# A change to a kernel

A Trainium2 kernel in Tile. Each change is traced through the code before it is run; then its result is given, and at the end why.

## The inputs

From the reference program:

~~~python
D_MODEL = 1024
BATCH = 1
SEQ = 1024
DEPTH = 1
ATT_HEADS = 8
ATT_KV_HEADS = 2
ATT_HEAD_DIM = 64
ATT_GROUP = ATT_HEADS // ATT_KV_HEADS
ATT_Q_DIM = ATT_HEADS * ATT_HEAD_DIM
ATT_KV_DIM = ATT_KV_HEADS * ATT_HEAD_DIM
WINDOW = 128
ATT_BLOCK = 128
ROPE_DIM = ATT_HEAD_DIM // 4
ROPE_THETA = 500000.0
GLA_HEADS = 4
GLA_KEY_DIM = D_MODEL // 2
GLA_VAL_DIM = D_MODEL
GLA_DK = GLA_KEY_DIM // GLA_HEADS
GLA_DV = GLA_VAL_DIM // GLA_HEADS
GLA_GATE_RANK = 16
GLA_GATE_NORM = 16.0
GLA_CHUNK = 64
N_EXPERTS = 16
EXPERT_FF = D_MODEL
CAPACITY_FACTOR = 2
PLE_DIM = 256
EPS = 1e-6
IN_SIZES = (ATT_Q_DIM, ATT_KV_DIM, ATT_KV_DIM,
            GLA_KEY_DIM, GLA_KEY_DIM, GLA_VAL_DIM, GLA_VAL_DIM,
            GLA_GATE_RANK, GLA_GATE_RANK, D_MODEL, D_MODEL)
IN_DIM = ATT_Q_DIM + 2 * ATT_KV_DIM + 2 * GLA_KEY_DIM + 2 * GLA_VAL_DIM + 2 * GLA_GATE_RANK + 2 * D_MODEL
kernel_name = "hybrid_swa_gla_ecmoe_block"
_drawn_inputs = setup_inputs
def setup_inputs(seed: int = 0) -> dict:
    key = jax.random.key(seed)
    ks = jax.random.split(key, 32)
    f32 = jnp.float32
    L, D = DEPTH, D_MODEL
    def w(k, shape, fan_in):
        return jax.random.normal(k, shape, f32) * (fan_in ** -0.5)
    def gain(k, shape):
        return 1.0 + 0.1 * jax.random.normal(k, shape, f32)
    x = jax.random.normal(ks[0], (BATCH, SEQ, D), f32)
    p = jax.random.normal(ks[1], (L, BATCH, SEQ, PLE_DIM), f32)
    offsets = jax.random.randint(ks[2], (BATCH, 1), 0, 1024, dtype=jnp.int32)
    positions = jnp.arange(SEQ, dtype=jnp.int32)[None, :] + offsets
    return {
        "x": x,
        "p": p,
        "positions": positions,
        "norm_mix": gain(ks[3], (L, D)),
        "w_in": w(ks[4], (L, D, IN_DIM), D),
        "gla_gate_up_fwd": w(ks[5], (L, GLA_GATE_RANK, GLA_KEY_DIM), GLA_GATE_RANK),
        "gla_gate_bias_fwd": 1.0 + 0.5 * jax.random.normal(ks[6], (L, GLA_KEY_DIM), f32),
        "gla_gate_up_bwd": w(ks[7], (L, GLA_GATE_RANK, GLA_KEY_DIM), GLA_GATE_RANK),
        "gla_gate_bias_bwd": 1.0 + 0.5 * jax.random.normal(ks[8], (L, GLA_KEY_DIM), f32),
        "attn_sink": 0.5 * jax.random.normal(ks[9], (L, ATT_HEADS), f32),
        "gla_norm": gain(ks[10], (L, GLA_VAL_DIM)),
        "w_branch_attn": w(ks[11], (L, ATT_Q_DIM, D), ATT_Q_DIM),
        "w_branch_gla": w(ks[12], (L, GLA_VAL_DIM, D), GLA_VAL_DIM),
        "w_out": w(ks[13], (L, D, D), D),
        "norm_ffn": gain(ks[14], (L, D)),
        "w_router": w(ks[15], (L, D, N_EXPERTS), D),
        "w_exp_gate": w(ks[16], (L, N_EXPERTS, D, EXPERT_FF), D),
        "w_exp_up": w(ks[17], (L, N_EXPERTS, D, EXPERT_FF), D),
        "w_exp_down": w(ks[18], (L, N_EXPERTS, EXPERT_FF, D), EXPERT_FF),
        "norm_ple": gain(ks[19], (L, D)),
        "w_ple_gate": w(ks[20], (L, D, D), D),
        "w_ple": w(ks[21], (L, PLE_DIM, D), PLE_DIM),
        "norm_final": gain(ks[22], (D,)),
    }
def setup_inputs(seed=0):
    import zlib
    import numpy as np
    out = dict(_drawn_inputs(seed))
    spreads = {}
    factors = {'attn_sink': 8.0, 'norm_ple': 3.221}
    for name, (base, spread) in spreads.items():
        noise = np.random.default_rng([zlib.crc32(name.encode()), seed]).standard_normal(out[name].shape)
        drawn = base * np.exp(spread * noise) if base else spread * noise
        out[name] = __import__('jax').numpy.asarray(drawn.astype(out[name].dtype))
    for name, factor in factors.items():
        out[name] = (out[name] * factor).astype(out[name].dtype)
    return out
~~~

## The kernel

This version passes the check below. Parts that the changes do not touch are left out, as marked.

~~~python
import math
from contextlib import ExitStack, contextmanager
from functools import partial
import concourse.bass as bass
import concourse.tile as tile
from concourse import mybir
from concourse._compat import with_exitstack
F32 = mybir.dt.float32
F32R = mybir.dt.float32r
BF16 = mybir.dt.bfloat16
I32 = mybir.dt.int32
U8 = mybir.dt.uint8
# ... lines 13 to 16 left out
X = mybir.AxisListType.X
T = 1024
NT = 8
D = 1024
KC = 8
# ... lines 22 to 26 left out
SIZE = {F32: 4, F32R: 4, I32: 4, BF16: 2, U8: 1}
class Lines:
    def __init__(self, pool, behind=0):
        self.pool, self.behind = pool, behind
    def tile(self, shape, dt, behind=0, **kw):
        n = math.prod(shape[1:])
        if self.behind:
            at = behind // SIZE[dt]
            t = self.pool.tile([shape[0], n + self.behind // SIZE[dt]], dt, **kw)[:, at:at + n]
            return self.shaped(t, shape)
        per = 128 // SIZE[dt]
        if n % per == 0:
            return self.pool.tile(shape, dt, **kw)
        return self.shaped(self.pool.tile([shape[0], -(-n // per) * per], dt, **kw)[:, 0:n], shape)
# ... lines 41 to 46 left out
def lines(pool, behind=0):
    with pool as p:
        yield Lines(p, behind)
# ... lines 50 to 56 left out
):
# ... lines 58 to 64 left out
    def pool(name, bufs=1, side=None, space=None, behind=0):
        kw = {}
        if side:
            kw["side"] = side
        if space is not None:
            kw["space"] = space
        if space != DRAM:
            kw["reuse_waits"] = "tile"
        made = tc.tile_pool(name=name, bufs=bufs, **kw)
        return made if space is not None or name == "small" else lines(made, behind)
    ctx.enter_context(tc.tile_pool(name="edge", bufs=1, side="right")).tile([128, 24], F32, name="edge")
    const = ctx.enter_context(pool("const"))
    small = ctx.enter_context(pool("small", bufs=3))
    ctx.enter_context(tc.tile_pool(name="edge_small", bufs=1)).tile([128, EDGE_SMALL], F32, name="edge_small")
    dram = ctx.enter_context(pool("dram", space=DRAM))
    ps = ctx.enter_context(pool("ps", bufs=2, space=PSUM))
    wraw = ctx.enter_context(pool("wraw", bufs=2))
    BUFS = {"mm": 2, "tr": 2, "a": 2, "b": 2}
    def bank(tag="mm"):
        return ps.tile([128, 512], F32, tag=tag, name="ps_" + tag, bufs=BUFS[tag])
    def bcast_row(ap1d, n):
        return bass.AP(tensor=ap1d.tensor, offset=ap1d.offset, ap=[[0, 128], [1, n]])
    in_order, behind = [False], [None]
    def on_pe(ins):
        if in_order[0]:
            if behind[0] is not None:
                tc.add_manual_dep(ins.ins, behind[0].name,
                                  mybir.DependencyInfo(mybir.DependencyClass.NoSync, mybir.DependencyReason.DATA),
                                  reason="program order")
            behind[0] = ins.ins
        return ins
    def matmul(*args, **kw):
        return on_pe(nc.tensor.matmul(*args, **kw))
    def turn(*args):
        return on_pe(nc.tensor.transpose(*args))
    def split(hi, lo, src, eng=nc.vector):
        return nc.scalar.copy(hi, src), eng.tensor_sub(lo, src, hi)
# ... lines 102 to 105 left out
    def rstd_of(ssum, n, n_col=1, sp=None, eng=nc.vector):
        sp = sp or small
        shape = [128, n_col]
        v = sp.tile(shape, F32, name=f"rs_v{n_col}")
        eng.tensor_scalar(v, ssum, 1.0 / n, EPS, op0=ALU.mult, op1=ALU.add)
# ... lines 111 to 113 left out
        eng.tensor_scalar(y.bitcast(I32), t.bitcast(I32), -1.0, float(0x5F3759DF), op0=ALU.mult, op1=ALU.add)
        for c in (-3.0, -12.0, None):
# ... lines 116 to 120 left out
            if c is not None:
                eng.scalar_tensor_tensor(y, t, c, y, op0=ALU.add, op1=ALU.mult)
            else:
                eng.tensor_scalar(t, t, -0.5 / 4096, 1.5 / 16, op0=ALU.mult, op1=ALU.add)
                eng.tensor_mul(y, y, t)
        return y
    ident = const.tile([128, 128], F32, name="ident")
    nc.gpsimd.memset(ident, 1.0)
    nc.gpsimd.affine_select(ident, ident, pattern=[[1, 128]], compare_op=ALU.is_equal,
# ... lines 130 to 135 left out
    aT_h = aT_pool.tile([128, KC, T], F32R, name="aT_h")
    aT_l = aT_pool.tile([128, KC, T], F32R, name="aT_l")
    sinkb = const.tile([128, 8], F32, name="sinkb")
    cols = const.tile([128, 40], F32, name="cols")
    gnorm, nfcol, plcol, posc = cols[:, 0:8], cols[:, 16:24], cols[:, 24:32], cols[:, 32:40]
# ... lines 141 to 143 left out
    def small_constants(tmpc, after, behind):
# ... lines 145 to 149 left out
        nc.scalar.dma_start(sinkb, bcast_row(sink, 8))
# ... lines 151 to 153 left out
        pt = bank("a")
        turn(pt[:, 0:32], gst, ident[0:32, 0:32])
        turn(pt[:, 32:40], posf, ident[0:8, 0:8])
        nc.vector.tensor_copy(cols, pt[:, 0:40])
# ... lines 158 to 160 left out
        with tc.issue_after(behind):
            nc.vector.tensor_copy(identb, ident)
            nc.vector.tensor_scalar(bmask, jp, 0.0, None, op0=ALU.is_lt)
            nc.vector.tensor_scalar(tri, jp, 0.0, None, op0=ALU.is_ge)
            nc.vector.tensor_scalar(nsink, sinkb, -1.0, None, op0=ALU.mult)
    cosT = const.tile([128, 8, 8], F32, name="cosT")
    sinT = const.tile([128, 8, 8], F32, name="sinT")
    iot = const.tile([128, 128], BF16, name="iot")
    nc.gpsimd.iota(iot, pattern=[[1, 128]], base=1, channel_multiplier=0, allow_small_or_imprecise_dtypes=True)
    tok = const.tile([128, NT, 2], BF16, name="tok")
    nc.gpsimd.iota(tok[:, :, 0], pattern=[[128, NT]], base=0, channel_multiplier=0, allow_small_or_imprecise_dtypes=True)
    nc.gpsimd.iota(tok[:, :, 1], pattern=[[0, NT]], base=0, channel_multiplier=1, allow_small_or_imprecise_dtypes=True)
    posT = const.tile([128, NT, NE], BF16, name="posT")
    TOK = 192
    whl = ctx.enter_context(pool("whl", bufs=4, behind=256))
    def piece(loads, kc=KC, n=256, hl=None, cuts=1, eng=nc.vector, behind=0):
        raw = wraw.tile([128, kc, n], F32, tag="raw", name="raw")
        h, l = [(hl or whl).tile([128, kc, n], F32R, tag=x if hl else "hi", name=x, behind=behind)
                for x in ("wh", "wl")]
        for i in range(cuts):
            ks = slice(i * kc // cuts, (i + 1) * kc // cuts)
            for c0, ap in loads:
                nc.sync.dma_start(raw[:, ks, c0:c0 + ap.shape[1]], ap.rearrange("(c p) n -> p c n", p=128)[:, ks])
        for i in range(cuts):
            ks = slice(i * kc // cuts, (i + 1) * kc // cuts)
            split(h[:, ks], l[:, ks], raw[:, ks], eng[i] if type(eng) is tuple else eng)
        return h, l
    def proj_tok(ps_ap, w, t, c0, n):
        tt = slice(t * 128, (t + 1) * 128)
# ... lines 190 to 201 stand in the diff
    sg_d = dram.tile([2, D, T], F32, name="sg_d")
    m1_d = dram.tile([D, T], F32, name="m1_d")
    oT_d = dram.tile([D, T], F32, name="oT_d")
    b_d = dram.tile([4, 4, 128, 512], F32, name="b_d")
# ... lines 206 to 219 stand in the diff
                    nc.gpsimd.dma_start(sg_d[g, r0:r0 + 128, half * 512:half * 512 + 512], s1)
            if type(sg) is not list:
                nc.gpsimd.dma_start(sg_d[g, r0:r0 + 128].rearrange("p (h t) -> p h t", h=2), sg)
    sB = ExitStack()
    qtp = sB.enter_context(pool("qtp", bufs=NT))
    atA = sB.enter_context(pool("atA", bufs=2))
    gp = sB.enter_context(pool("gp"))
    new_sg = lambda: gp.tile([128, 2, 512], F32, tag="sgr", name="sgr", bufs=2)
    kT_h = atA.tile([128, 2, T], F32R, name="kT_h", bufs=1)
    kT_l = atA.tile([128, T], F32R, name="kT_l", bufs=1)
    va = atA.tile([128, NT, 128], F32, name="va", bufs=1)
    identb = atA.tile([128, 128], BF16, name="identb", bufs=1)
    amask = atA.tile([128, 2, 128], BF16, name="amask", bufs=1)
    nc.gpsimd.memset(amask, 0.0)
    nc.gpsimd.affine_select(amask[:, 0], amask[:, 0], pattern=[[1, 128]], compare_op=ALU.is_ge,
                            fill=-1e30, base=0, channel_multiplier=-1)
    nc.gpsimd.affine_select(amask[:, 1], amask[:, 1], pattern=[[-1, 128]], compare_op=ALU.is_ge,
                            fill=-1e30, base=0, channel_multiplier=1)
    nsink = atA.tile([128, 8], F32, name="nsink", bufs=1)
    def rope(dst, t, nh, pre):
        v = dst.rearrange("p (h d) -> p h d", d=64)
        t1, t2 = v[:, :, 0:8], v[:, :, 8:16]
        cs = cosT[:, t].unsqueeze(1).to_broadcast([128, nh, 8])
        sn = sinT[:, t].unsqueeze(1).to_broadcast([128, nh, 8])
        tm = [atA.tile([128, nh, 8], F32, name=f"{pre}{i}", bufs=1) for i in range(4)]
        nc.vector.tensor_tensor(tm[0], t1, cs, op=ALU.mult)
        nc.vector.tensor_tensor(tm[1], t2, sn, op=ALU.mult)
        nc.vector.tensor_tensor(tm[2], t2, cs, op=ALU.mult)
# ... lines 248 to 250 left out
    def kv_tile(t):
        pq = bank("mm")
        proj_tok(pq[:, 0:256], w_kv, t, 0, 256)
        nc.vector.tensor_copy(va[:, t], pq[:, 128:256])
        kt = atA.tile([128, 128], F32, name="kt", bufs=1)
        nc.scalar.copy(kt, pq[:, 0:128])
        rope(kt, t, 2, "rk")
        return kt
    def k_turned(t, kt):
        pt = bank("a")
        tt = slice(t * 128, (t + 1) * 128)
        turn(pt[:, 0:128], kt, ident)
        for g in range(2):
            r, o = [slice(i * 64, i * 64 + 64) for i in (g, 1 - g)]
            nc.scalar.copy(kT_h[r, g, tt], pt[r, 0:128])
            nc.gpsimd.tensor_copy(kT_h[o, g, tt], kT_h[r, g, tt])
            nc.vector.tensor_sub(kT_l[r, tt], pt[r, 0:128], kT_h[r, g, tt])
    qts, qT, w_q = [], {}, []
    def q_proj(t):
        qt = qtp.tile([128, 512], F32, name="qt")
        pq = bank("b")
        for g in range(2):
            proj_tok(pq[:, g * 256:(g + 1) * 256], w_q[g], t, 0, 256)
        nc.scalar.copy(qt.rearrange("p (c g d) -> p g c d", g=2, d=64),
                       pq.rearrange("p (g c d) -> p g c d", g=2, d=64))
        rope(qt, t, 8, "rq")
        qts.append(qt)
    with pool("wqp", behind=256) as wqp, pool("pro", bufs=2) as pro, pool("pro1") as pro1:
        nmix = gp.tile([128, D], F32, tag="sgr", name="nmix", bufs=2)
        ss = pro1.tile([128, NT], F32, name="ssx")
        xts = []
        def load_x(t):
            xt = pro.tile([128, D], F32, name="xt", bufs=4)
            nc.sync.dma_start(xt, x[t * 128:(t + 1) * 128])
            xts.append(xt)
        load_x(0)
        nc.sync.dma_start(nmix, bcast_row(norm_mix, D))
        w_kv = piece([(0, w_in[:, C_KA:C_KA + 256])], cuts=2, eng=(nc.vector, nc.gpsimd), behind=TOK)
        load_x(1)
        w_q.append(piece([(0, w_in[:, 0:256])], cuts=2, behind=TOK))
        load_x(2)
        w_q.append(piece([(0, w_in[:, 256:512])], hl=wqp, cuts=2, behind=64))
        load_x(3)
        rs = {}
        def norm_tile(t):
            if t + 4 < NT:
                load_x(t + 4)
            if t in (0, 1, 2, 4, 6):
                grp = range(t, t + (2 if t > 1 else 1))
                for u in grp:
                    junk = pro.tile([128, D], F32, name="a")
                    nc.scalar.activation(junk, xts[u], AF.Square, accum_out=ss[:, u:u + 1])
# ... lines 303 to 308 left out
            else:
                for cs, eng in ((slice(0, 512), nc.vector), (slice(512, D), nc.gpsimd)):
                    eng.tensor_mul(a[:, cs], xts[t][:, cs], nmix[:, cs])
                diag = pro1.tile([128, 128], F32, name="diag")
                made = nc.vector.tensor_scalar(diag, ident, rs[t], None, op0=ALU.mult)
            for g in range(2):
                pt = bank("tr")
                for c in range(4):
                    o, i = slice(c * 128, (c + 1) * 128), slice((g * 4 + c) * 128, (g * 4 + c + 1) * 128)
                    if t:
                        turn(pt[:, o], a[:, i], ident)
# ... lines 320 to 322 left out
                turned = split(aT_h[sl], aT_l[sl], pt.rearrange("p (c t) -> p c t", c=4))[1]
# ... lines 324 to 327 left out
        def rotary():
# ... lines 329 to 336 left out
            nc.vector.tensor_scalar(nrd, ang, 1.0 / (2 * math.pi), MAGIC, op0=ALU.mult, op1=ALU.add)
            nc.vector.tensor_scalar(nrd, nrd, -MAGIC, None, op0=ALU.add)
            for c in (C1, C2, C3):
                nc.vector.scalar_tensor_tensor(ang, nrd, -c, ang, op0=ALU.mult, op1=ALU.add)
            nc.vector.tensor_scalar(ang, ang, 3.1415925, -3.1415925, op0=ALU.min, op1=ALU.max)
            nc.scalar.activation(sinT, ang, AF.Sin)
            nc.scalar.activation(cosT, ang, AF.Sin, scale=0.5)
            nc.vector.tensor_mul(cosT, cosT, cosT)
            nc.vector.tensor_scalar(cosT, cosT, -2.0, 1.0, op0=ALU.mult, op1=ALU.add)
# ... lines 346 to 360 left out
    def z_proj():
        with pool("zw") as zw:
            wz = zw.tile([128, KC, 32], F32, name="wz")
            nc.scalar.dma_start(wz, w_in[:, C_Z:C_Z + 32].rearrange("(c p) n -> p c n", p=128))
            wzp = zw.tile([128, KC, 64], F32R, name="wzp")
            split(wzp[:, :, 0:32], wzp[:, :, 32:64], wz)
            nc.gpsimd.memset(zT[96:128].bitcast(F32), 1.0)
            for half in range(2):
                hs = slice(half * 512, half * 512 + 512)
                pz = bank()
                for k in range(KC):
                    if k:
                        matmul(pz[0:32], wzp[:, k, 0:32], aT_l[:, k, hs], start=False, stop=False)
                    matmul(pz[0:64], wzp[:, k], aT_h[:, k, hs], start=k == 0, stop=k == KC - 1)
                    if k == 0:
                        matmul(pz[0:32], wzp[:, k, 0:32], aT_l[:, k, hs], start=False, stop=False)
                z2 = zw.tile([32, 512], F32, name="z2", bufs=2)
                nc.scalar.copy(z2, pz[32:64])
                z = zw.tile([32, 512], F32, name="z", bufs=2)
                nc.vector.tensor_add(z, z2, pz[0:32])
                nc.scalar.copy(zT[0:32, hs], z)
                nc.gpsimd.tensor_copy(zT[32:64, hs], zT[0:32, hs])
                nc.vector.tensor_sub(zT[64:96, hs], z, zT[0:32, hs])
            U0 = zw.tile([128, 2, 512], F32, name="U0")
            nc.gpsimd.memset(U0, 0.0)
            for d, (up, bias) in enumerate(((up_f, bias_f), (up_b, bias_b))):
                for b in range(3):
                    nc.scalar.dma_start(U0[b * 32 + d * 16:b * 32 + d * 16 + 16, d], up)
                for b in range(2):
                    nc.scalar.dma_start(U0[96 + b:97 + b, d], bias.unsqueeze(0))
            nc.scalar.copy(U, U0)
# ... lines 392 to 398 left out
            nc.vector.tensor_scalar(him, lowm, -1.0, 1.0, op0=ALU.mult, op1=ALU.add)
            nc.vector.tensor_copy(U[32:64], ul[32:64])
            nc.vector.tensor_scalar(ul[96:128], ul[96:128], lowm[96:128], None, op0=ALU.mult)
            nc.vector.scalar_tensor_tensor(U[96:128], U[96:128].bitcast(F32), him[96:128], ul[96:128],
                                           op0=ALU.mult, op1=ALU.add)
    gate_proj(0, 0, new_sg)
    z_proj()
    with pool("lp") as lp:
        one = lp.tile([128, 128], F32, name="one")
        nc.gpsimd.memset(one, 1.0)
        for h in range(4):
            if h:
                gate_proj(0, h, new_sg)
            lt = lp.tile([128, 4, 512], F32, name="lt", bufs=2)
            lm = lp.tile([128, 4, 512], F32, name="lm", bufs=2)
            for u in (3, 2, 1, 0):
                pp = bank("a")
# ... lines 416 to 420 left out
            nc.scalar.activation(lt, lt, AF.Exp, scale=-1.0)
            nc.scalar.activation(lt, lt, AF.Ln, bias=1.0)
            mid = small.tile([128, 4, 2, 2], F32, name="mid")
            for u in (3, 2, 1, 0):
                nc.vector.tensor_sub(lt[:, u], lm[:, u], lt[:, u])
                for c in range(4):
                    ls = slice(c * 128, c * 128 + 128)
                    a, b = lm[:, u, ls], lt[:, u, ls]
                    if c >= 2:
                        a, b = a[:, ::-1], b[:, ::-1]
                    nc.vector.tensor_tensor_scan(a, one, b, 0.0, op0=ALU.mult, op1=ALU.add)
                bc = lm[:, u].rearrange("p (c l) -> p c l", l=128)
                md = mid[:, u].rearrange("p d c -> p (d c)")
                nc.vector.tensor_copy(md, bc[:, :, 63])
                nc.gpsimd.tensor_tensor(bc, bc, md.unsqueeze(2).to_broadcast([128, 4, 128]), op=ALU.subtract)
                nc.gpsimd.dma_start(b_d[h, u], lm[:, u])
            nc.scalar.activation(em[:, h].rearrange("p d (u c) -> p d u c", c=2),
                                 mid.rearrange("p u d c -> p d u c"), AF.Exp, scale=1.0 / 16)
    sU.close()
    ap2 = sB.enter_context(pool("at2", bufs=2))
    def q_tile(t):
        pt = bank("tr")
        for c in range(4):
            turn(pt[:, c * 128:(c + 1) * 128], qts[t][:, c * 128:(c + 1) * 128], ident)
        qhl = ap2.tile([128, 2, 4, 128], F32R, name="qT")
        pt = pt.rearrange("p (c t) -> p c t", c=4)
        for g in range(2):
            r, o = [slice(i * 64, i * 64 + 64) for i in (g, 1 - g)]
            nc.scalar.copy(qhl[r, g], pt[r])
# ... lines 450 to 490 stand in the diff
            rd = small.tile([128, 2, 2], F32, name="rd")
            nc.vector.tensor_add(rd, den, es)
            nc.vector.reciprocal(rd, rd)
            for g in range(2):
# ... lines 495 to 553 stand in the diff
    g2 = sC.enter_context(pool("g2"))
    gnh = g2.tile([128, 8], F32, name="gnh")
    nc.vector.tensor_scalar(gnh, gnorm, 0.5, None, op0=ALU.mult)
    def gla_head(h):
        hc = slice(h * 128, (h + 1) * 128)
        w_v = piece([(0, w_in[:, C_VG + h * 256:C_VG + (h + 1) * 256])], behind=TOK)
        v_h = g2.tile([128, NT, 256], F32R, name="v_h")
        v_l = g1.tile([128, NT, 256], F32R, name="v_l")
        for u in range(4):
            pv = bank().rearrange("p (a n) -> p a n", a=2)
            for a in range(2):
                proj_tok(pv[:, a], w_v, 2 * (3 - u) + a, 0, 256)
            tt = slice(2 * (3 - u), 2 * (3 - u) + 2)
            split(v_h[:, tt], v_l[:, tt], pv)
        w_qk = piece([(0, w_in[:, C_QG + h * 128:C_QG + (h + 1) * 128]),
                      (128, w_in[:, C_KG + h * 128:C_KG + (h + 1) * 128])])
        egm = g2.tile([128, 2, 8], F32, name="egm", bufs=2)
        Q = {}
        def half_qk(half):
            qr = g1.tile([128, 512], F32, name="qr")
            kr = g1.tile([128, 512], F32, name="kr")
            pq = bank()
            proj_T(pq, w_qk, half, 0)
            nc.scalar.mul(qr, pq, 128.0 ** -0.5)
            pk = bank()
            proj_T(pk, w_qk, half, 128)
            nc.scalar.copy(kr, pk)
            return qr, kr
        def quarter(u, qr, kr):
# ... lines 583 to 588 left out
            nc.scalar.activation(ep, bd, AF.Exp, scale=1.0 / 16)
            nc.scalar.activation(en, bd, AF.Exp, scale=-1.0 / 16)
            cs = slice(2 * u, 2 * u + 2)
            epc = ep.rearrange("p d (c l) -> p d c l", l=128)
            nc.vector.tensor_copy(egm[:, 0, cs], epc[:, 0, :, 127])
            nc.vector.tensor_copy(egm[:, 1, cs], epc[:, 1, :, 0])
# ... lines 595 to 598 left out
            split(qf[0], qf[1], ep[:, 0])
            split(qb[0], qb[1], ep[:, 1])
            pt = bank("tr")
            for i in range(4):
                turn(pt[:, i * 128:(i + 1) * 128],
                                    en.rearrange("p d l -> p (d l)")[:, i * 128:(i + 1) * 128], ident)
# ... lines 605 to 607 left out
            split(ktk[0], ktk[1], pt4)
# ... lines 609 to 611 left out
        def state(prev, f, kv):
# ... lines 613 to 615 left out
            else:
                nc.vector.scalar_tensor_tensor(w, prev[0], prev[1], kv, op0=ALU.mult, op1=ALU.add)
# ... lines 618 to 631 left out
        def intra(u):
            ensure(u)
            _, _, ep, en, _ = Q[u]
            pa = bank("a").rearrange("p (d c l) -> p d c l", d=2, c=2)
# ... lines 636 to 640 left out
            nc.scalar.copy(am, pa[:, 0])
# ... lines 642 to 645 left out
            split(amh, aml, am)
            AM[u] = amh, aml
        intra(3)
        for u in (3, 2, 1, 0):
            qf, qb, _, _, ktk = Q[u]
            amh, aml = AM[u]
            po = bank("b").rearrange("p (a n) -> p a n", a=2)
            for j in (1, 0):
# ... lines 654 to 656 left out
                pk = bank("a").rearrange("p (d n) -> p d n", d=2)
                if n > 0:
                    mm3(pk[:, 1], ktk[0][:, 1, j], ktk[1][:, 1, j], v_h[:, n], v_l[:, n], True, True)
                    ensure((n - 1) // 2)
                    f = small.tile([128, 1], F32, name="fb")
                    nc.vector.tensor_mul(f, egm[:, 1, n:n + 1], em[:, h, 1, n - 1:n])
                    st, sp = state(st, f, pk[:, 1])
                if n < 7:
                    mm3(pk[:, 0], ktk[0][:, 0, j], ktk[1][:, 0, j], v_h[:, n], v_l[:, n], True, True)
                    nc.scalar.copy(kvf[:, n], pk[:, 0])
                if j == 0 and u:
                    intra(u - 1)
                mm3(po[:, j], amh[:, j], aml[:, j], v_h[:, n], v_l[:, n], True, old is None)
                if old is not None:
                    mm3(po[:, j], qb[0][:, ls], qb[1][:, ls], old[0], old[1], False, True)
            nc.scalar.copy(oa[:, 2 * u:2 * u + 2], po)
        w_r = piece([(0, w_in[:, C_RG + h * 256:C_RG + (h + 1) * 256])])
        w_g = gate_piece(1, 3) if h == 3 else None
        st, sp = None, None
        for n in range(1, 8):
            f = small.tile([128, 1], F32, name="ff")
            nc.vector.tensor_mul(f, egm[:, 0, n - 1:n], em[:, h, 0, n:n + 1])
            st, sp = state(st, f, kvf[:, n - 1])
            po = bank("b")
            qf = Q[n // 2][0]
            ls = slice((n % 2) * 128, (n % 2) * 128 + 128)
            mm3(po[:, 0:256], qf[0][:, ls], qf[1][:, ls], sp[0], sp[1], True, True)
            nc.vector.tensor_add(oa[:, n], po[:, 0:256], oa[:, n])
        rT = g2.tile([128, 2, T], F32, name="rT")
        for c in range(2):
            for half in range(2):
                pr = bank()
                proj_T(pr, w_r, half, c * 128)
                th = g2.tile([128, 512], F32, name="th")
                nc.scalar.activation(th, pr, AF.Tanh, scale=0.5)
                nc.vector.scalar_tensor_tensor(rT[:, c, half * 512:half * 512 + 512], th, 1.0, pr,
                                               op0=ALU.add, op1=ALU.mult)
        dst = rT if h < 3 else wraw.tile([128, 2, T], F32, tag="raw", name="raw")
        ss = small.tile([128, NT], F32, name="ss8")
        for n in range(NT):
            jk = g2.tile([128, 256], F32, tag="am", name="jk")
            nc.scalar.activation(jk, oa[:, n], AF.Square, accum_out=ss[:, n:n + 1])
# ... lines 699 to 701 left out
        for c in range(2):
            for half in range(2):
                pt = bank("tr")
                for i in range(4):
                    turn(pt[:, i * 128:(i + 1) * 128],
                                        oa[:, half * 4 + i, c * 128:(c + 1) * 128], ident)
                hs = slice(half * 512, half * 512 + 512)
                nc.vector.scalar_tensor_tensor(dst[:, c, hs], pt, gnh[:, 2 * h + c:2 * h + c + 1], rT[:, c, hs],
# ... lines 710 to 721 left out
    def slot(p, shape, dt=F32):
        return p.tile([128, *shape], dt, tag="hi" if p is whl else "raw", name="slot")
    def parts(raw, shape, pools, eng=nc.vector):
        hi, lo = [slot(p, shape, F32R) for p in pools]
        nc.scalar.copy(hi, raw)
# ... lines 727 to 734 left out
        raw = slot(p, shape)
        last_load[0] = queue.dma_start(raw, ap.rearrange("(c p) n -> p c n", p=128)).ins
        return raw
    def mpiece(w, k0, c0, rawp, pools, eng=nc.vector, gain=None, queue=nc.sync):
        raw = loaded(rawp, (4, 512), w[k0 * 128:(k0 + 4) * 128, c0:c0 + 512], queue)
        if gain is None:
            return parts(raw, (4, 512), pools, eng)
        hi, lo = [slot(p, (4, 512), F32R) for p in pools]
# ... lines 743 to 748 left out
    def bg_load(q, p):
        return loaded(p, (KC, 256), w_bg[:, q * 256:(q + 1) * 256])
    bg = [parts(bg_load(0, rawX), (KC, 256), LL)]
    oT = []
    for h, rp in enumerate((rawX, wraw, rawX)):
        oT.append(parts(loaded(rp, (2, T), oT_d[h * 256:(h + 1) * 256]), (2, T), AA if h < 2 else (rawB, rawB)))
    after_oT = last_load[0]
    oT.append(parts(oT_last, (2, T), (rawE, rawE)))
    with pool("sgp", bufs=2, side="right") as sgp:
        gate_proj(1, 3, lambda: [sgp.tile([128, 512], F32, name="sgh") for _ in range(2)], w_g)
# ... lines 759 to 762 left out
    mT = [slot(rawC, (KC, 256)) for _ in range(4)]
    for q in range(4):
        if q + 1 < 4:
            bg.append(parts(bg_load(q + 1, wraw if q == 0 else rawX), (KC, 256), LL))
        wh, wl = bg[q]
        rows = slice(q * 256, q * 256 + 256)
        sg2, m12, pms = [], [], {}
        for half in range(2):
            hs = slice(half * 512, half * 512 + 512)
            sg = mg.tile([128, 2, 512], F32, name="sg2")
            m1 = mg.tile([128, 2, 512], F32, name="m1r")
            with tc.issue_after(after_oT):
                nc.sync.dma_start(sg, sg_d[1, rows, hs].rearrange("(c p) t -> p c t", p=128))
                nc.sync.dma_start(m1, m1_d[rows, hs].rearrange("(c p) t -> p c t", p=128))
            sg2.append(sg)
            m12.append(m1)
        groups = [(half, c) for half in range(2) for c in range(2)]
        if q == 0:
            order = [(k, g) for k in range(KC) for g in groups]
        else:
            order = [(k, (half, c)) for half in range(2) for k in range(KC) for c in range(2)]
        for k, (half, c) in order:
            if k == 0:
                pms[half, c] = bank("b" if half else "mm")
            hs = slice(half * 512, half * 512 + 512)
            cs = slice(c * 128, c * 128 + 128)
            mm3(pms[half, c], wh[:, k, cs], wl[:, k, cs], oT[k // 2][0][:, k % 2, hs], oT[k // 2][1][:, k % 2, hs],
                k == 0, k == KC - 1)
            if k == KC - 1:
                sg = sg2[half][:, c]
                nc.vector.scalar_tensor_tensor(sg, sg, 1.0, pms[half, c], op0=ALU.add, op1=ALU.mult)
                for i in range(2):
                    ts = slice(i * 256, i * 256 + 256)
                    nc.vector.tensor_add(mT[2 * half + i][:, 2 * q + c], sg[:, ts], m12[half][:, c, ts])
# ... lines 797 to 810 left out
    wr = o1.tile([128, KC, 32], F32, name="wr")
# ... lines 812 to 814 left out
    for k in range(KC):
# ... lines 816 to 820 left out
    top, b1, b2, part, other = [o1.tile([128, 128], F32, name=x) for x in ("top", "b1", "b2", "part", "other")]
    for z in (*[cand[t] for t in (0, 4, 6, 7)], other):
        nc.gpsimd.memset(z, 0.0)
    def largest(src, dst, n):
        for r in range(n // 8):
            m8 = dst[:, 8 * r:8 * r + 8]
            nc.vector.max(m8, src)
            if r < n // 8 - 1:
                nc.vector.match_replace(out=src, in_to_replace=m8, in_values=src, imm_value=-1.0)
# ... lines 830 to 894 left out
    def p_product(pw, pT, wp, i, halves=range(2)):
        for c in halves:
            cc = slice(c * 512, c * 512 + 512)
            po = bank("b")
# ... lines 899 to 902 left out
    def w_half(t, c, between):
# ... lines 904 to 911 left out
        po = bank("mm")
# ... lines 913 to 942 left out
    def affinities(t):
# ... lines 944 to 948 left out
        nmx = small.tile([128, 1], F32, name="nmx1")
        nc.vector.tensor_reduce(nmx, lg, axis=X, op=ALU.max, negate=True)
        nc.vector.tensor_mul(nmx, nmx, rs)
        aff = affA[:, t]
        den = small.tile([128, 1], F32, name="den1")
        nc.scalar.activation(aff, lg, AF.Exp, bias=nmx, scale=rs, accum_out=den)
# ... lines 955 to 981 left out
    in_order[0] = True
    for t in range(NT):
# ... lines 984 to 992 left out
        if t == 5:
            pT = slot(rawC, (2, 4, 2, 128), F32R)
# ... lines 995 to 1018 left out
    pt = bank("a")
# ... lines 1020 to 1072 left out
        pt = bank(tag)
# ... lines 1074 to 1081 left out
        hi, lo = [slot(rawE if n % 3 == 2 else whl, (2, D), F32R) for _ in range(2)]
# ... lines 1083 to 1095 left out
    def hl_pair(po, name, **kw):
        return [po.tile([128, KC, 128], F32R, name=name + x, **kw) for x in ("_h", "_l")]
# ... lines 1098 to 1101 left out
    def begin(e):
        st[e]["xt"] = hl_pair(e2, "xt")
        col = st[e]["col"] = eg.tile([128, NE + 1], F32, name="col", bufs=NE)
        for g in range(2):
            here, _ = turned(st[e]["xg"], *st[e]["xt"], g, "a")
        with tc.issue_after(here.ins):
            nc.scalar.copy(col, st[e]["xg"][:, D:TW])
    def gate(e, after):
        s = st[e]
        s["hid"] = e2.tile([128, D], F32, name="hid")
        pg = two_banks()
# ... lines 1113 to 1146 left out
    def tokens_of(e, after=None):
# ... lines 1148 to 1150 left out
    def ahead(e):
        if e < NE:
            begin(e)
        if e + 1 < NE:
            gather(e + 1)
# ... lines 1156 to 1167 left out
    in_order[0] = False
# ... lines 1169 to 1174 left out
    pT = next_slot((2, 4, 2, 128), F32R)
# ... lines 1176 to 1185 left out
    def rows(src, t, n=2):
        r = next_pool().tile([128, 2, D], F32, tag="raw", name="raw")
# ... lines 1188 to 1196 left out
        nfin = next_pool().tile([128, 2, D], F32, tag="raw", name="raw")[:, 0]
# ... lines 1198 to 1204 left out
        pt = bank("tr")
# ... lines 1206 to 1216 left out
        nc.scalar.activation(junk, ht, AF.Square, accum_out=ss)
# ... lines 1218 to 1221 left out
    def ple(t):
# ... lines 1223 to 1228 left out
        for i, (c0, n) in enumerate(groups):
            po = bank("mm")
            for k in range(KC):
                w = wg[k // 4, c0 // 512]
                ws = slice(c0 % 512, c0 % 512 + n)
                mm3(po[:, 0:n], nT[0][:, k], nT[1][:, k], w[0][:, k % 4, ws], w[1][:, k % 4, ws], k == 0, k == KC - 1)
            cc = slice(c0, c0 + n)
            sg = f2.tile([128, 512], F32, name="sg3")[:, 0:n]
# ... lines 1237 to 1240 left out
        sm = small.tile([128, 1], F32, name="ssm")
# ... lines 1242 to 1258 left out
def kernel(**inputs):
# ... lines 1260 to 1265 left out
    arrays, args = {}, []
    for name in _INS:
        a = _np.ascontiguousarray(inputs[name])
        arrays[f"in_{name}_dram"] = a
        args.append(nc.dram_tensor(f"in_{name}_dram", a.shape, _mybir.dt.from_np(a.dtype), kind="ExternalInput").ap())
    for i, (shape, dtype) in enumerate(_OUTS):
        dt = _mybir.dt.from_np(_np.dtype(dtype))
        args.append(nc.dram_tensor(f"out_{i}_dram", shape, dt, kind="ExternalOutput").ap())
# ... lines 1274 to 1278 left out
~~~

## The check

Each version is built for the chip and then run in the instruction-level simulator with its race detector on. The run must end, and the outputs must be finite and agree with the reference within bounds. A version can fail by a data race, a semaphore race, a deadlock, NaN or inf, wrong values, a read of memory that it has not written, or a refusal by the build. The simulator fills memory that was never written with NaN and refuses most reads of bytes that still belong to an earlier tile. Tile gives a tile its slot at its first write; tiles of one tag take their slots in the order in which the code first writes them, while other ready work may be reordered; a deadlock over slots is found when the kernel is built. The race detector takes semaphore waits and drains, with what follows from them, as order. Queue order serves between TensorE's matmuls and transposes, except in the row-tile case below; on another engine it does not order a compute instruction's write after an earlier compute instruction's read, whatever the distance. It also counts as data races, when nothing orders them, two engines on one PSUM bank and 32-partition quadrant, reads included; two matmuls from different row tiles of one tiling mode into one bank and quadrant; and two Pool instructions in which different Q7 cores both read or both write the same 16 partitions, the cores being counted from each operand's start partition. A wait on an engine's compute instruction covers its earlier compute instructions. Most reads of SBUF or PSUM bytes last written under another tensor's name are refused, padding included.

## Change 1, to the kernel above

~~~diff
--- before.py
+++ after.py
@@ -190,12 +190,16 @@
         for k in range(KC):
             mm3(ps_ap, aT_h[:, k, tt], aT_l[:, k, tt], w[0][:, k, c0:c0 + n], w[1][:, k, c0:c0 + n],
                 k == 0, k == KC - 1)
-    def proj_T(ps_ap, w, half, c0, src=None, nk=KC):
+    def proj_T(*args, **kw):
+        for _ in steps_T(*args, **kw):
+            pass
+    def steps_T(ps_ap, w, half, c0, src=None, nk=KC):
         sh, sl = src or (aT_h, aT_l)
         tt = slice(half * 512, half * 512 + 512)
         for k in range(nk):
             mm3(ps_ap, w[0][:, k, c0:c0 + 128], w[1][:, k, c0:c0 + 128], sh[:, k, tt], sl[:, k, tt],
                 k == 0, k == nk - 1)
+            yield
     sZ = ExitStack()
     zp = sZ.enter_context(pool("zp"))
     em = zp.tile([128, 4, 2, 8], F32, name="em")
@@ -206,14 +210,19 @@
     def gate_piece(g, q):
         base = (C_GA, C_GG)[g]
         return piece([(0, w_in[:, base + q * 256: base + (q + 1) * 256])])
-    def gate_proj(g, q, new, w=None, cols=range(2)):
+    def gate_proj(*args, **kw):
+        for _ in gate_steps(*args, **kw):
+            pass
+    def gate_steps(g, q, new, w=None, ahead=None):
         w = w or gate_piece(g, q)
-        for c in cols:
+        for c in range(2):
+            if c and ahead:
+                ahead()
             r0 = (q * 2 + c) * 128
             sg = new()
             for half in range(2):
                 pg = bank("mm")
-                proj_T(pg, w, half, c * 128)
+                yield from steps_T(pg, w, half, c * 128)
                 s1 = sg[half] if type(sg) is list else sg[:, half]
                 nc.scalar.activation(s1, pg, AF.Tanh, scale=0.5)
                 if type(sg) is list:
@@ -450,41 +459,41 @@
             nc.vector.tensor_sub(qhl[o, g], pt[r], qhl[r, g])
         qT[t] = qhl
     atT = {}
-    def attn_block(b):
+    S = {}
+    def around(b):
         lo_b, hi_b = max(0, b - 1), min(NT - 1, b + 1)
-        nk = hi_b - lo_b + 1
-        if b % 4 == 0:
-            atT[b // 4] = (ap2.tile([128, 4, 512], F32R, name="atT_h", bufs=1),
-                           ap2.tile([128, 4, 512], F32R, name="atT_l", bufs=1))
-        ah, al = atT[b // 4]
-        qhl = qT[b]
-        ks = slice(lo_b * 128, (hi_b + 1) * 128)
+        return lo_b, hi_b - lo_b + 1
+    sinks = [v.rearrange("p (g c) -> p g c", g=2) for v in (sinkb, nsink)]
+    def scores(i, c):
+        b, cp = i // 2, i % 2
+        lo_b, nk = around(b)
+        qhl, hc = qT[b], 2 * cp + c
+        ks = slice(lo_b * 128, (lo_b + nk) * 128)
         n = nk * 128
-        sinks = [v.rearrange("p (g c) -> p g c", g=2) for v in (sinkb, nsink)]
-        for cp in range(2):
+        if c == 0:
+            S[i] = ([[None] * 2 for _ in range(2)], small.tile([128, 2, 2], F32, name="nmx"),
+                    small.tile([128, 2, 2], F32, name="den"))
+        sm, nmx, den = S[i]
+        pss = [bank("a") for _ in range(2)]
+        for g in range(2):
+            matmul(pss[g][:, 0:n], qhl[:, g, hc], kT_h[:, g, ks], start=True, stop=False)
+        for g in range(2):
+            r = slice(g * 64, g * 64 + 64)
+            matmul(pss[g][:, 0:n], qhl[r, g, hc], kT_l[r, ks], start=False, stop=False)
+        for g in range(2):
+            if b > 0:
+                matmul(pss[g][:, 0:128], identb, amask[:, 0], start=False, stop=b == NT - 1)
+            if b < NT - 1:
+                matmul(pss[g][:, n - 128:n], identb, amask[:, 1], start=False, stop=True)
+        for g in range(2):
+            sm[g][c] = ap2.tile([128, 384], F32, name="sm", bufs=6)
+            nm = nmx[:, g, c:c + 1]
+            nc.vector.tensor_reduce(nm, pss[g][:, 0:n], axis=X, op=ALU.max, negate=True)
+            nc.vector.tensor_scalar(nm, nm, 0.125, sinks[1][:, g, hc:hc + 1], op0=ALU.mult, op1=ALU.min)
+            nc.scalar.activation(sm[g][c][:, 0:n], pss[g][:, 0:n], AF.Exp, bias=nm, scale=0.125,
+                                 accum_out=den[:, g, c:c + 1])
+        if c == 1:
             cs = slice(2 * cp, 2 * cp + 2)
-            sm = [[ap2.tile([128, 384], F32, name="sm", bufs=6) for _ in range(2)] for _ in range(2)]
-            nmx = small.tile([128, 2, 2], F32, name="nmx")
-            den = small.tile([128, 2, 2], F32, name="den")
-            for c in range(2):
-                hc = 2 * cp + c
-                pss = [bank("a") for _ in range(2)]
-                for g in range(2):
-                    matmul(pss[g][:, 0:n], qhl[:, g, hc], kT_h[:, g, ks], start=True, stop=False)
-                for g in range(2):
-                    r = slice(g * 64, g * 64 + 64)
-                    matmul(pss[g][:, 0:n], qhl[r, g, hc], kT_l[r, ks], start=False, stop=False)
-                for g in range(2):
-                    if b > 0:
-                        matmul(pss[g][:, 0:128], identb, amask[:, 0], start=False, stop=b == NT - 1)
-                    if b < NT - 1:
-                        matmul(pss[g][:, n - 128:n], identb, amask[:, 1], start=False, stop=True)
-                for g in range(2):
-                    nm = nmx[:, g, c:c + 1]
-                    nc.vector.tensor_reduce(nm, pss[g][:, 0:n], axis=X, op=ALU.max, negate=True)
-                    nc.vector.tensor_scalar(nm, nm, 0.125, sinks[1][:, g, hc:hc + 1], op0=ALU.mult, op1=ALU.min)
-                    nc.scalar.activation(sm[g][c][:, 0:n], pss[g][:, 0:n], AF.Exp, bias=nm, scale=0.125,
-                                         accum_out=den[:, g, c:c + 1])
             es = small.tile([128, 2, 2], F32, name="es")
             nc.vector.tensor_add(es, sinks[0][:, :, cs], nmx)
             nc.scalar.activation(es, es, AF.Exp)
@@ -495,59 +504,108 @@
                 for c in range(2):
                     nc.vector.tensor_scalar(sm[g][c][:, 0:n], sm[g][c][:, 0:n], rd[:, g, c:c + 1],
                                             None, op0=ALU.mult)
-            po = bank("b")[:, 0:256]
-            for j in range(nk):
-                pt = bank("tr")
-                for g in range(2):
-                    for c in range(2):
-                        o = (g * 2 + c) * 128
-                        turn(pt[:, o:o + 128], sm[g][c][:, j * 128:(j + 1) * 128], ident)
-                pT = ap2.tile([128, 512], F32, name="PT", bufs=3)
-                nc.scalar.copy(pT, pt)
-                for g in range(2):
-                    r = slice(g * 64, g * 64 + 64)
-                    matmul(po[r], va[:, lo_b + j, r], pT[:, g * 256:g * 256 + 256],
-                                     start=j == 0, stop=j == nk - 1)
-            qs = slice((b % 4) * 128, (b % 4) * 128 + 128)
-            split(ah[:, cs, qs], al[:, cs, qs], po.rearrange("p (c t) -> p c t", c=2))
-    n_m1 = [0]
-    def m1_half(half, q):
+    def weighted(i, between):
+        b, cp = i // 2, i % 2
+        lo_b, nk = around(b)
+        if i % 8 == 0:
+            atT[b // 4] = (ap2.tile([128, 4, 512], F32R, name="atT_h", bufs=1),
+                           ap2.tile([128, 4, 512], F32R, name="atT_l", bufs=1))
+        ah, al = atT[b // 4]
+        sm = S.pop(i)[0]
+        po = bank("b")[:, 0:256]
+        pTs = {}
+        def sm_turned(j):
+            pt = bank("tr")
+            for g in range(2):
+                for c in range(2):
+                    o = (g * 2 + c) * 128
+                    turn(pt[:, o:o + 128], sm[g][c][:, j * 128:(j + 1) * 128], ident)
+            pTs[j] = ap2.tile([128, 512], F32, name="PT", bufs=3)
+            nc.scalar.copy(pTs[j], pt)
+        sm_turned(0)
+        sm_turned(1)
+        for j in range(nk):
+            between(j)
+            for g in range(2):
+                r = slice(g * 64, g * 64 + 64)
+                matmul(po[r], va[:, lo_b + j, r], pTs[j][:, g * 256:g * 256 + 256], start=j == 0, stop=j == nk - 1)
+            if j + 2 < nk:
+                sm_turned(j + 2)
+        cs = slice(2 * cp, 2 * cp + 2)
+        qs = slice((b % 4) * 128, (b % 4) * 128 + 128)
+        split(ah[:, cs, qs], al[:, cs, qs], po.rearrange("p (c t) -> p c t", c=2))
+    def m1_piece(q):
         wba_v = w_ba.rearrange("(g c d) n -> g d c n", g=2, d=64)
-        hs = slice(half * 512, half * 512 + 512)
         raw = wraw.tile([128, 4, 512], F32, tag="raw", name="raw")
         for g in range(2):
             nc.sync.dma_start(raw[g * 64:(g + 1) * 64], wba_v[g][:, :, q * 512:(q + 1) * 512])
         wh, wl = [whl.tile([128, 4, 512], F32R, tag="hi", name=x) for x in ("wh", "wl")]
         split(wh, wl, raw)
-        for c2 in range(2):
-            n_m1[0] += 1
-            if n_m1[0] % 3:
+        return wh, wl
+    m1_sg, m1_at = [], [0]
+    def m1_gate():
+        n = m1_at[0]
+        if n < 8:
+            half, r0 = n // 4, n % 4 * 256
+            hs = slice(half * 512, half * 512 + 512)
+            if n % 3:
                 sg = gp.tile([128, 2, 512], F32, tag="sgr", name="sgr", bufs=2)
             else:
                 sg = ap2.tile([128, 2, 512], F32, name="sgm", bufs=1)
+            nc.sync.dma_start(sg, sg_d[0, r0:r0 + 256, hs].rearrange("(c p) t -> p c t", p=128))
+            m1_sg.append(sg)
+            m1_at[0] += 1
+    def m1_steps(half, q, w, ahead=None):
+        hs = slice(half * 512, half * 512 + 512)
+        for c2 in range(2):
+            if c2 and ahead:
+                ahead()
+            m1_gate()
+            sg = m1_sg.pop(0)
             rows = slice(q * 512 + c2 * 256, q * 512 + c2 * 256 + 256)
-            nc.sync.dma_start(sg, sg_d[0, rows, hs].rearrange("(c p) t -> p c t", p=128))
             for c in range(2):
                 pm = bank("mm")
-                proj_T(pm, (wh, wl), 0, (c2 * 2 + c) * 128, src=atT[half], nk=4)
+                yield from steps_T(pm, w, 0, (c2 * 2 + c) * 128, src=atT[half], nk=4)
                 nc.vector.scalar_tensor_tensor(sg[:, c], sg[:, c], 1.0, pm, op0=ALU.add, op1=ALU.mult)
             nc.gpsimd.dma_start(m1_d[rows, hs].rearrange("(c p) t -> p c t", p=128), sg)
-    def half_gate(b):
-        if b % 2:
-            half_w[0] = gate_piece(1, b // 2)
-        gate_proj(1, b // 2 if b % 2 else b // 2 - 1, new_sg, half_w[0], (1 - b % 2,))
-    half_w = [None]
+    jobs = [("g", 0), ("g", 1), ("g", 2), ("m", 0, 0), ("m", 0, 1), ("m", 1, 0), ("m", 1, 1)]
+    ws = {}
+    def prepare(n):
+        if n < len(jobs):
+            kind, *at = jobs[n]
+            ws[n] = gate_piece(1, at[0]) if kind == "g" else m1_piece(at[1])
+            if n == 3:
+                m1_gate()
+    def all_steps():
+        for n, (kind, *at) in enumerate(jobs):
+            ahead = partial(prepare, n + 1)
+            yield from gate_steps(1, at[0], new_sg, ws[n], ahead) if kind == "g" else m1_steps(*at, ws[n], ahead)
+    others = all_steps()
+    def other(n):
+        for _ in range(n):
+            next(others, None)
+    prepare(0)
+    in_order[0] = True
     q_tile(0)
-    for b in range(NT):
-        if b + 1 < NT:
-            q_tile(b + 1)
-        attn_block(b)
-        if 0 < b < 7:
-            half_gate(b)
-        if b > 5:
-            m1_half(0, b - 6)
-    m1_half(1, 0)
-    m1_half(1, 1)
+    other(1)
+    scores(0, 0)
+    other(3)
+    scores(0, 1)
+    other(2)
+    units = 2 * NT
+    for i in range(units):
+        if i + 1 < units:
+            scores(i + 1, 0)
+            other(4)
+            scores(i + 1, 1)
+        def between(j):
+            other(1)
+            if j == 1 and i % 2 == 0 and i + 2 < units:
+                q_tile(i // 2 + 1)
+        weighted(i, between)
+        other(1)
+    other(1000)
+    in_order[0], behind[0] = False, None
     sB.close()
     sC = ExitStack()
     g1 = sC.enter_context(pool("g1"))
~~~

### Trace

1. The hunks, in order.
   - `proj_T` becomes a driver over the generator `steps_T`: one `mm3` per yield, same operands.
   - `gate_proj` becomes a driver over `gate_steps`. `cols` goes and `ahead` comes in; tags "mm", "sgr", "hi", "raw".
   - `attn_block` splits into `scores(i, c)` (tags "a", "sm", small `nmx`/`den`/`es`/`rd`) and `weighted(i, between)` (tags "b", "tr", "PT", "atT_h", "atT_l").
   - `m1_half` splits into `m1_piece`, `m1_gate` and `m1_steps` (tags "raw", "hi", "sgr", "sgm", "mm").
   - A `jobs` list is fed by `other(n)`, and the attention loop now runs with `in_order[0] = True`.

2. Generators and names. `yield from A if kind == "g" else B` parses as `yield from (A if … else B)`, so each job delegates properly. The call `gate_proj(1, 3, lambda…, w_g)` passes four positionals, which `gate_steps` accepts. `other` is rebound later to a tile in `top, b1, b2, part, other`, but `between` has finished by then. `behind[0]` is reset to None. These close.

3. Step counts. A gate job is 2 columns × 2 halves × 8 = 32 steps, and three make 96. An m job is 2 × 2 × 4 = 16 steps, and four make 64. The total is 160.
   - Before the loop: 1 + 3 + 2 = 6.
   - Unit i below 15 adds 4 + nk + 1, with nk 2 for b = 0 and 7, else 3.
   - After unit 1: 20. After unit 7: 68. After unit 8: 76. After unit 9: 84. After unit 10: 92. After unit 11: 100. After unit 13: 116. After unit 14: 123. After unit 15: 126.

4. Is `atT` read before it is written? Job ("m", 0, 0) starts at step 97, in `between(0)` of unit 11. `atT[0]` was completed by unit 7's split. Job ("m", 1, 0) starts at step 97 + 32 = 129, inside `other(1000)` after unit 15. So no KeyError and no unwritten read.

5. Are the sigmoid tiles matched to rows? `m1_gate` n = 0..7 gives half n // 4 and rows n % 4 × 256, popped in the same order as (half, q, c2). n = 0, 3, 6 use "sgm" (one slot). n = 3 is requested after the store of n = 0 has been written in code. On "sgr", n = 1 and 2 hold two slots, and n = 4 is asked for after n = 1 was stored. The loads read `sg_d[0]`, written by the four `gate_proj(0, h, …)` calls. Closed.

6. Weights. `prepare(n + 1)` takes the second pair of the four "hi" slots while job n holds the first. Job n - 1's pair has had its last matmul in code by then. `raw` is freed by the split. Closed.

7. The six "sm" slots. Unit i holds 4, `scores(i+1, 0)` takes 2, and `scores(i+1, 1)` needs 2 more before `weighted(i)`. Does TensorE block? The matmuls of `scores(i+1, 1)` write only the two "a" banks, which the activations of c = 0 free. The Exp activations wait for a slot, freed by the turns of `weighted(i)`. Those turns need "tr", and the PT copies, another tag, can be scheduled ahead of the waiting Exp. For nk = 3, `sm_turned(2)` follows the j = 0 matmuls and all four slots are freed. `scores(i+2, 0)` then finds "a" drained. No cycle here.

8. `qT` has two slots. `q_tile(2)` comes in `weighted(2)`. The last reader of `qT[0]` is `scores(1, 1)`, earlier in code, and `qT[1]` is made in `weighted(0)`, before `scores(2, 0)`. i = 12 makes `q_tile(7)`. PT has three slots, each freed by its own product. Closed.

9. PSUM. `po[r]` uses output partitions 0:64 and 64:128, different quadrants, with full K from `va`. `pss[0]` takes only the row tile at 0 and `pss[1]` only the one at 64. The "mm" chains lie in other banks, so interleaving clears no foreign written bits; the Trainium skill's PSUM page limits the clearing to the bank and quadrants written. Closed.

10. "atT_h" and "atT_l" have `bufs=1`. Who must finish before `atT[1]` gets the slot? `weighted(8)` makes it (i % 8 == 0), and its first write is the split `ah[:, cs, qs]` at the end of unit 8, at code step about 75. The slot is freed only after every accessor of `atT[0]`. Those include the matmuls of ("m", 0, 0) and ("m", 0, 1), steps 97 to 128. Step 128 falls in `other(1000)`, after unit 15.

11. Can those matmuls be pulled ahead? The old loop ran with `in_order[0]` False. There `m1_half(0, …)` at b = 6, 7 could be scheduled before later attention products, so one slot sufficed. Now `on_pe` adds a NoSync edge from each TensorE instruction to the one before it. The body of `mm3` is in lines left out; `z_proj` shows the same product form written with `matmul`, and only a body bypassing the wrapper would escape the chain.

12. Following the banks:
   - Unit 8's `po` holds a "b" bank until its split, which cannot write without the slot.
   - Unit 9's `po` holds the second "b" bank; its split writes the same `atT[1]`.
   - Unit 10's first `matmul(po[r], …)`, near step 89, needs a third "b" bank; there are only two.
   - The chain holds every later TensorE instruction behind it, step 97 included.
   
   So unit 10's product waits for unit 8's split. The split waits for the release of `atT[0]`. The release waits for step 128, and step 128 waits for unit 10's product. The cycle closes over slots on every schedule.

13. Ranking. Steps 4 to 9 leave no read, value or bank fault. The cycle in step 12 holds whatever the reordering on ACT and DVE, since all its edges are slots plus forced TensorE order. It would be found while the kernel is built, before any simulation. The residual doubt is the unseen `mm3` body. The forecast is a deadlock over the single `atT` slot.

Verdict before the run: it deadlocks (chance of passing: 5 in 100).

### Result

The version deadlocked.

~~~text
DeadlockException: Deadlock detected!
Tile sgm_3697 (needed by I-3698, InstDMACopy from kernel.py::555) is waiting for a slot of tag 'sgm' (without tag= or offset=, a tile's tag is its name) of pool 'at2' (bufs=1); all of that tag's slots are held by sgm_3244.
Tile wh_3578 (needed by I-3580, InstTensorCopy from kernel.py::101) is waiting for a slot of tag 'hi' of pool 'whl' (bufs=4); all of that tag's slots are held by wh_2790, wh_3240, wl_2791, wl_3241.
Tile raw_3898 (needed by I-3899, InstDMACopy from kernel.py::541) is waiting for a slot of tag 'raw' (without tag= or offset=, a tile's tag is its name) of pool 'wraw' (bufs=2); all of that tag's slots are held by raw_3575, raw_3802.
Tile atT_h_3104 (needed by I-3155, InstTensorCopy from kernel.py::101) is waiting for a slot of tag 'atT_h' (without tag= or offset=, a tile's tag is its name) of pool 'at2' (bufs=1); all of that tag's slots are held by atT_h_2236.
Tile sgr_3582 (needed by I-3583, InstDMACopy from kernel.py::555) is waiting for a slot of tag 'sgr' (without tag= or offset=, a tile's tag is its name) of pool 'gp' (bufs=2); all of that tag's slots are held by sgr_3246, sgr_3466.
Tile sm_3317 (needed by I-3320, InstActivation from kernel.py::493) is waiting for a slot of tag 'sm' (without tag= or offset=, a tile's tag is its name) of pool 'at2' (bufs=6); all of that tag's slots are held by sm_3172, sm_3176, sm_3202, sm_3206, sm_3287, sm_3291.
Tile ps_b_3335 (needed by I-3355, InstMatmult from kernel.py::97) is waiting for a slot of tag 'b' of pool 'ps' (bufs=2); all of that tag's slots are held by ps_b_3106, ps_b_3220.
If the tiles on a line above must be live at the same time, raise bufs= for their tag or give some of them another tag.
  line 1332, in kernel: with _tile.TileContext(nc) as tc:
~~~

## Trying a fix

Step 12 found it: atT_h_3104 (I-3155) waits for atT_h_2236, and ps_b_3335 (I-3355), unit 10's product, for ps_b_3106 and ps_b_3220. Half 0's jobs must precede that product in TensorE order; reordering spares the second atT pair's 16 KiB.

~~~diff
--- before.py
+++ after.py
@@ -569,5 +569,5 @@
                 nc.vector.scalar_tensor_tensor(sg[:, c], sg[:, c], 1.0, pm, op0=ALU.add, op1=ALU.mult)
             nc.gpsimd.dma_start(m1_d[rows, hs].rearrange("(c p) t -> p c t", p=128), sg)
-    jobs = [("g", 0), ("g", 1), ("g", 2), ("m", 0, 0), ("m", 0, 1), ("m", 1, 0), ("m", 1, 1)]
+    jobs = [("g", 0), ("g", 1), ("m", 0, 0), ("m", 0, 1), ("g", 2), ("m", 1, 0), ("m", 1, 1)]
     ws = {}
     def prepare(n):
@@ -575,5 +575,5 @@
             kind, *at = jobs[n]
             ws[n] = gate_piece(1, at[0]) if kind == "g" else m1_piece(at[1])
-            if n == 3:
+            if n == 2:
                 m1_gate()
     def all_steps():
@@ -590,12 +590,12 @@
     other(1)
     scores(0, 0)
-    other(3)
+    other(1)
     scores(0, 1)
-    other(2)
+    other(1)
     units = 2 * NT
     for i in range(units):
         if i + 1 < units:
             scores(i + 1, 0)
-            other(4)
+            other(4 if i < 8 else 12 if i < 10 else 2)
             scores(i + 1, 1)
         def between(j):
~~~

Half 0's jobs now take steps 65 to 96. Exactly 64 steps precede unit 7's split, and 97 are done after unit 9, so the slot is released before unit 10's product. Exactly 128 precede unit 15's split, so half 1 starts afterwards. No tile grows. The risks are these tight counts and the "sgr" tile prefetched across the third gate job, whose two columns then share the other slot in turn. A pass is likely. Chance of passing: 80 in 100.

The patched version passed the check.

The run confirms that the patched order builds and passes, in the check and not on a chip. The patch cures the cycle. It gives up the even spacing: `other(12)` in units 8 and 9, then `other(2)`. The counts of 64 and 128 leave little slack, while four more steps follow step 96 before unit 10's first product; another job length or mask must be recounted. "Half 0's jobs must precede that product" is too strong: a second slot for `atT_h` and `atT_l`, or copying `po` out of its bank with a slot for each copy of units 8 to 15, would also break the cycle.

## Why change 1 failed

A slot is freed only after the last reader of the tile that holds it, and `on_pe` forbids TensorE to move that reader forward. The message gives the first half, the code the second. The old loop had the same `bufs=1`, but with `in_order[0]` False the readers in `m1_half(0, …)` could be issued ahead of later attention products. The lines of the message other than those for `atT_h` and `b` are likely consequences.

On a chip. The build stops while the instructions are being ordered, so no program exists and nothing reaches a chip.

The trace in hindsight. The forecast of a deadlock was right. Steps 10 to 12 decided it, and the recounts hold: 20 steps after unit 1, 68 after unit 7, 126 after unit 15, 160 in all.

Step 9 is false in "`pss[0]` takes only the row tile at 0 and `pss[1]` only the one at 64": `qhl[:, g, hc]` and `identb` use all 128 rows, and only the `kT_l` product uses 64. The verdict did not rest on it.

Step 11 rested on the left-out body of `mm3`; the deadlock fits a body that goes through the ordered wrapper. Step 7's waiting Exp shows in the message as sm_3317, likely behind the same product and not a cycle of its own.

The patched version keeps the single slot and the forced order, so the place of the readers in that order was enough to decide the case.

To carry over. When a change forces program order on TensorE, find for every tag, whatever its `bufs`, the last access, on any engine, to the tile that holds a slot and the first write of the tile that takes the slot next. If that access comes later in the code and is made by, or waits for, a TensorE instruction, check whether a TensorE instruction before that one needs that write, directly or through slots or PSUM banks that the wait keeps held.
